# A change to a kernel

A Trainium2 kernel in raw Bass. Each change is traced through the code before it is run; then its result is given, and at the end why.

## The inputs

From the reference program:

~~~python
D_MODEL = 1024
BATCH = 1
SEQ = 512
DEPTH = 2
CHUNK = 64
N_MIXERS = 2
POOL_WINDOWS = (2, 4, 8, 16)
N_POOL_GROUPS = len(POOL_WINDOWS)
POOL_GROUP_DIM = D_MODEL // N_POOL_GROUPS
CONV_WIDTH = 3
D_FF = ((8 * D_MODEL // 3 + 255) // 256) * 256
N_SUB = 3
N_MOD = 3
RMS_EPS = 1e-6
N_POOL_LAYERS = (DEPTH + 1) // 2
N_CONV_LAYERS = DEPTH // 2
DEPTH_2 = 1
GRID_W = 64
CTX_LEN = 256
HEAD_DIM = 128
N_Q_HEADS = 8
N_KV_HEADS = 2
Q_PER_KV = N_Q_HEADS // N_KV_HEADS
Q_BLOCK = 128
ROPE_THETA = 10000.0
GLA_HEADS = 4
GLA_DK = D_MODEL // (2 * GLA_HEADS)
GLA_DV = D_MODEL // GLA_HEADS
GLA_GATE_RANK = 16
GLA_GATE_NORM = 16.0
GLA_CHUNK = 64
D_FF_2 = 4 * D_MODEL
EPS = 1e-6
IN_SIZES = (
    N_KV_HEADS * HEAD_DIM,
    N_KV_HEADS * HEAD_DIM,
    GLA_HEADS * GLA_DK,
    GLA_HEADS * GLA_DV,
    GLA_GATE_RANK,
    GLA_GATE_RANK,
    N_Q_HEADS * HEAD_DIM,
    GLA_HEADS * GLA_DK,
    GLA_HEADS * GLA_DV,
    D_MODEL,
    D_MODEL,
)
N_CTX_GROUPS = 6
def setup_inputs(seed=0):
    out = dict(first_inputs(seed))
    for name, value in second_inputs(seed + 1).items():
        if name != "x":
            out[name + "_2"] = value
    return out
def setup_inputs(seed=0):
    import zlib
    import numpy as np
    out = dict(_drawn_inputs(seed))
    spreads = {}
    factors = {'ctx_2': 3.956,
     'c_ctx_2': 3.236,
     'norm1_2': 8.0,
     'q_norm_2': 8.0,
     'k_norm_2': 8.0,
     'w_gk_fwd_2': 5.098,
     'b_gk_fwd_2': 22.434,
     'w_gk_bwd_2': 4.707,
     'b_gk_bwd_2': 21.472,
     'gla_norm_2': 23.188,
     'norm2_2': 16.267}
    for name, (base, spread) in spreads.items():
        noise = np.random.default_rng([zlib.crc32(name.encode()), seed]).standard_normal(out[name].shape)
        drawn = base * np.exp(spread * noise) if base else spread * noise
        out[name] = jnp.asarray(drawn.astype(out[name].dtype))
    for name, factor in factors.items():
        out[name] = (out[name] * factor).astype(out[name].dtype)
    return out
~~~

## The kernel

This version passes the check below. Parts that the changes do not touch are left out, as marked.

~~~python
from contextlib import ExitStack
import numpy as np
import concourse.bass as bass
from concourse import mybir
P = 128
D = 1024
KD = D // P
T = 512
TC = 256
TA = T + TC
F = 2816
FH = F // P // 2
# ... lines 13 to 36 left out
VEC_ROWS = {}
# ... lines 38 to 49 left out
FFN_UNITS = 2 * (IN_UNITS + OUT_UNITS)
U_FFN = [0, FFN_UNITS + 1, 2 * FFN_UNITS + 1, 3 * FFN_UNITS + 1 + 16]
U_POOL = FFN_UNITS
U_CONV = 3 * FFN_UNITS + 1
# ... lines 54 to 96 left out
class At:
# ... lines 98 to 104 left out
    def v(self):
        return self.base if self.i is None else self.i * self.stride + self.base
# ... lines 107 to 113 left out
def wait(eng, sem, at):
    assert at.base > 0 or at.i is None
    if at.base > 0:
        eng.wait_ge(sem, at.v)
def at(n):
    return At(n)
# ... lines 120 to 133 left out
def build(nc, ins, out):
    ctx_ = ExitStack()
    with ctx_:
        def sb(name, shape, dt=F32):
            return ctx_.enter_context(nc.sbuf_tensor(name, shape, dt))
# ... lines 139 to 142 left out
        W_RAW = [sb(f"w_raw{s}", [P, FULL]) for s in range(2)]
        W_HI = [sb(f"w_hi{s}", [P, FULL], F32R) for s in range(2)]
        W_LO = [sb(f"w_lo{s}", [P, FULL], F32R) for s in range(2)]
        X = sb("x_res", [P, KD, T])
        H_HI = sb("h_hi", [P, KD, TA], F32R)
        H_LO = sb("h_lo", [P, KD, TA], F32R)
        IDENT = sb("ident", [P, P])
        ONES_D = sb("ones_d", [P, 2])
        ONES = sb("ones", [P, P])
        ONES_HD = sb("ones_hd", [P, 1])
        EPS_C = sb("eps_c", [P, 1])
        VECS = sb("vecs", [P, NVT * P])
        COND = sb("cond", [P, 24])
# ... lines 156 to 162 stand in the diff
        FLEX = sb("flex", [P, FLEX_KB * 256])
        FLEX0 = nc.sbuf_base - FLEX_KB * 1024
        def view(name, kb, shape, dt=F32):
            return nc.alloc_sbuf_tensor_at(name, shape, dt, offset=FLEX0 + int(kb * 1024))
        G_HI = view("g_hi", 0, [P, FH, T], F32R)
        G_LO = view("g_lo", 22, [P, FH, T], F32R)
        ADA = [view(f"ada{h}", 44 + 6 * h, [P, 1536]) for h in range(2)]
        ADA_FIRST = ADA + [view(f"ada_first{n}", 20 + 6 * n, [P, 1536]) for n in range(4)]
# ... lines 171 to 176 stand in the diff
        PH = view("pool_h", 0, [P, KD, T])
        PS_A = view("pool_a", 16, [P, 2, T])
        PS_B = view("pool_b", 20, [P, 2, T])
        EDGE = view("pool_edge", 24, [P, 4, 16])
        U_T = [view(f"conv_u{s}", 32 + 3 * s, [P, T + 2]) for s in range(2)]
# ... lines 182 to 236 left out
        BANK = [PS[:, b * T:(b + 1) * T] for b in range(8)]
# ... lines 238 to 252 left out
        mod_done = sem("mod_done")
# ... lines 254 to 262 left out
        sq_made = sem("sq_made")
        sq_summed = sem("sq_summed")
# ... lines 265 to 267 left out
        diag_made = sem("diag_made")
        rb_made = sem("rb_made")
        xr_made = sem("xr_made")
        h_made = sem("h_made")
        h_hi_made = sem("h_hi_made")
        h_ready = sem("h_ready")
# ... lines 274 to 308 left out
        out_sem = sem("out_written")
        def vec(name, n=0):
            return VECS[:, VEC_ROWS[name][0] + n:VEC_ROWS[name][0] + n + 1]
        def vecs(name, a, b):
            return VECS[:, VEC_ROWS[name][0] + a:VEC_ROWS[name][0] + b]
# ... lines 314 to 319 stand in the diff
        EARLY = {OUT_UNITS - 2: range(5), OUT_UNITS - 1: (5, 6)}
        H_BASE = {0: 0, 2: 8, 3: 16, 4: 24, 5: 32, 7: 40, 8: 56}
        MOD_READ = {g: g + 1 for g in range(6)} | {6: 8, 7: 9}
        MOD_DONE = {g: 2 * g + 2 for g in range(6)} | {6: 15, 7: 17}
        block = ctx_.enter_context(nc.Block())
        @block.sync
        def _(sp):
# ... lines 327 to 338 left out
            sp.dma_start(IDENT[:], ins["t_ident"]).then_inc(tab_landed, 16)
            def unit(u, kt, width, *src):
                wait(sp, lo_done, u - 1)
# ... lines 342 to 350 left out
            def ffn(f):
# ... lines 352 to 354 left out
                for half in range(2):
                    base = U_FFN[f] + half * (IN_UNITS + OUT_UNITS)
# ... lines 357 to 376 left out
            sp.wait_ge(evac_done, U_POOL)
# ... lines 378 to 439 left out
        def _(pool):
            nc.gpsimd.memset(ONES[:], 1.0).then_inc(const_ready, 1)
            nc.gpsimd.memset(ONES_D[:, 0:1], 1.0 / D)
            nc.gpsimd.memset(ONES_D[:, 1:2], 1.0 / DV)
            nc.gpsimd.memset(ONES_HD[:], 1.0 / HD).then_inc(const_ready, 1)
            nc.gpsimd.memset(EPS_C[:], EPS).then_inc(const_ready, 1)
            nc.gpsimd.memset(ACC[:], 0.0).then_inc(acc_cleared, 1)
            def ada(g, k):
                w, col = ada_view(g)
                for h in range(2):
                    wait(pool, ada_used[h], k + 8 * g)
# ... lines 451 to 463 left out
        def _(act):
            def split_hi(u):
                act.wait_ge(landed[u.slot], (u.half().times(32) + 32).v)
                wait(act, pe_done, u - 1)
                n = unit_size(u.base)
                nc.scalar.copy(W_HI[u.slot][:, 0:n], W_RAW[u.slot][:, 0:n]).then_inc(hi_done, 1)
# ... lines 470 to 489 stand in the diff
                for half in range(2):
                    base = U_FFN[f] + half * (IN_UNITS + OUT_UNITS)
                    def in_unit(j):
                        u = j + base
                        if half or j.i is not None or j.base:
                            split_hi(u + 1)
                        act.wait_ge(pe_done, (u + 1).v)
                        wait(act, evac_done, u - 1)
                        nc.scalar.activation(SA[u.slot][:], BANK[2 * u.slot][:], ACT.Silu).then_inc(silu_made, 1)
                    def out_unit(m):
                        split_hi(m + (base + IN_UNITS + 1))
                        if half and m.i is None and m.base >= OUT_UNITS - 2:
# ... lines 502 to 507 left out
            for k in range(KD):
                act.wait_ge(x_turned, k + 1)
                nc.scalar.copy(X[:, k, :], BANK[k % 4][:]).then_inc(x_made, 1)
            act.wait_ge(const_ready, 3)
            squares(0, lambda k: act.wait_ge(x_made, k + 1))
            split_hi(at(0))
            split_hi(at(1))
# ... lines 515 to 538 stand in the diff
                    split_hi(u + 1)
                act.wait_ge(pe_done, (u + 1).v)
                wait(act, evac_done, u - 1)
                nc.scalar.copy(C_T[u.slot][:], BANK[2 * u.slot][:]).then_inc(cv_c, 1)
            each(act, 8, 2, 0, cv_unit)
# ... lines 544 to 552 stand in the diff
            root(7)
            h_hi(7, 6)
            for k in range(KD):
                act.wait_ge(c_turned, 2 * (k // 2) + 2)
                nc.scalar.copy(C_X[:, k, :], BANK[k // 2][:, TC * (k % 2):TC * (k % 2 + 1)]).then_inc(c_made, 1)
            for k in range(KD):
                act.wait_ge(c_made, k + 1)
                wait(act, csq_summed, at(k - 1))
                nc.scalar.activation(SG[k % 2][:, 0:TC], C_X[:, k, :], ACT.Square).then_inc(csq_made, 1)
            act.wait_ge(cms_made, 1)
            nc.scalar.activation(STAT[:, 0:2], BANK[7][:, 0:2], ACT.Sqrt, bias=EPS_C[:]).then_inc(crt_made, 1)
            for k in range(KD):
                act.wait_ge(ch_made, k + 1)
                nc.scalar.copy(H_HI[:, k, T:TA], SG[k % 2][:, 0:TC]).then_inc(h_hi_made, 1)
            split_hi(at(U_LR + 1))
# ... lines 568 to 573 left out
            with act.Fori(0, GH_ // 2) as i:
                for s in range(2):
                    hd, u = At(s, i, 2), At(U_G + 3 * s, i, 6)
                    split_hi(u + 1)
                    for d in range(2):
                        zd = hd.times(2) + (d + 1)
                        bias = VECS[:, bass.ds((hd + VEC_ROWS[("b_gk_fwd_2", "b_gk_bwd_2")[d]][0]).v, 1)]
                        act.wait_ge(z_made, zd.v)
                        nc.scalar.activation(T1[:], WIDE[6], ACT.Identity, bias=bias).then_inc(z_out, 1)
# ... lines 583 to 585 left out
                        nc.scalar.activation(T2[:], T2[:], ACT.Ln, bias=1.0).then_inc(z_ln, 1)
# ... lines 587 to 590 left out
                        if d == 0:
                            split_hi(u + 2)
                        act.wait_ge(kdt_t, zd.v)
                        nc.scalar.copy(KDT[:].rearrange("p c t -> p (c t)"), WIDE[6]).then_inc(kdt_made, 1)
                        if d == 0:
                            split_hi(u + 3)
# ... lines 597 to 603 left out
                    for e in range(2):
                        nc.scalar.copy(O_N[e], BANK[pb + e][:]).then_inc(o_cp, 1)
# ... lines 606 to 608 left out
                    nc.scalar.activation(STAT[:, 0:4], BANK[6][:, 0:4], ACT.Sqrt, bias=EPS_C[:]).then_inc(o_rt, 1)
# ... lines 610 to 614 left out
            nc.scalar.activation(STAT[:, 0:12], BANK[6][:, 0:12], ACT.Sqrt, bias=EPS_C[:]).then_inc(k_rt, 1)
            split_hi(at(U_V + 1))
            with act.Fori(0, NKV) as kv:
                for ui in range(2):
# ... lines 619 to 629 left out
                    nc.scalar.activation(STAT[:, 0:8], BANK[6][:, 0:8], ACT.Sqrt, bias=EPS_C[:]).then_inc(q_rt, 1)
# ... lines 631 to 647 left out
            for k in range(KD):
                nc.scalar.copy(A_HI[:, k, :], AT_T[:, k, :]).then_inc(a_hi_made, 1)
            for k in range(KD):
                nc.scalar.copy(L_HI[:, k, :], O_T[:, k, :]).then_inc(a_hi_made, 1)
# ... lines 652 to 660 left out
            for k in range(KD):
                nc.scalar.copy(H_HI[:, k, 0:T], Y[:, k, :]).then_inc(y_hi_made, 1)
# ... lines 663 to 666 left out
            def quarter(q, last=False):
                for j in range(4):
# ... lines 669 to 672 left out
                    for m in range(2):
                        nc.scalar.activation(SA[m][:], BANK[2 * u.slot + m][:], ACT.Relu).then_inc(relu_made, 1)
                for j in range(4):
                    if not (last and j == 3):
                        split_hi(q.times(8) + (U_MLP + 5 + j))
# ... lines 678 to 680 left out
            for c in range(4):
                act.wait_ge(row_t, c + 1)
                nc.scalar.copy(X_ROWS[:, c, :], PS[:, 2 * T * (c % 2):2 * T * (c % 2 + 1)]).then_inc(out_made, 1)
        @block.vector
        def _(dve):
            def split_lo(u):
                dve.wait_ge(hi_done, (u + 1).v)
                n = unit_size(u.base)
                nc.vector.tensor_tensor(W_LO[u.slot][:, 0:n], W_RAW[u.slot][:, 0:n],
                                        W_HI[u.slot][:, 0:n].bitcast(F32), ALU.subtract).then_inc(lo_done, 1)
            def ada(g, k):
                for h in range(2):
# ... lines 693 to 695 left out
                    wait(dve, ada_used[h], k + 8 * g)
                    acc = ACC[:, 1536 * h:1536 * (h + 1)]
                    cond = 0 if g < 6 else 8
                    if g == 6:
                        n = 1536 if h == 0 else 512
                        acc_c = ACC_C[:, 1536 * h:1536 * h + n]
                        nc.vector.scalar_tensor_tensor(acc_c, ADA[h][:, 0:n], COND[:, bass.ds((k + 16).v, 1)],
                                                       acc_c, ALU.mult, ALU.add)
                    nc.vector.scalar_tensor_tensor(acc, ADA[h][:], COND[:, bass.ds((k + cond).v, 1)],
                                                   acc, ALU.mult, ALU.add).then_inc(ada_used[h], 1)
            def modulation(g):
                bias = vecs("ada_b", 24 * g, 24 * g + 24) if g < 6 else vecs("b_ada_2", 24 * (g - 6), 24 * (g - 6) + 24)
                gain = vecs("norm_g", 8 * g, 8 * g + 8) if g < 6 else vecs(("norm1_2", "norm2_2")[g - 6], 0, 8)
                dve.wait_ge(mod_summed, g + 1)
                m = MODS[:, 24 * g:24 * g + 24]
                nc.vector.tensor_tensor(m, BANK[7][:, 0:24], bias, ALU.add).then_inc(mod_read, 1)
                if g == 6:
                    nc.vector.tensor_tensor(MODS[:, 192:208], BANK[7][:, 24:40], bias[:, 0:16], ALU.add).then_inc(mod_read, 1)
                dve.wait_ge(mod_read, MOD_READ[g])
                nc.vector.scalar_tensor_tensor(GAIN[:, 8 * g:8 * g + 8], m[:, 8:16], 1.0, gain, ALU.add, ALU.mult).then_inc(mod_done, 1)
                gate = GATE[:, 8 * g:8 * g + 8]
                if g in FFN_NORM:
                    nc.vector.tensor_scalar(gate, m[:, 16:24], 0.5, None, ALU.mult).then_inc(mod_done, 1)
                elif g == 1:
                    nc.vector.tensor_tensor(gate, m[:, 16:24], vecs("pool_scale", 0, 8), ALU.mult).then_inc(mod_done, 1)
                else:
                    nc.vector.tensor_copy(gate, m[:, 16:24]).then_inc(mod_done, 1)
                if g == 6:
                    nc.vector.scalar_tensor_tensor(GAIN[:, 64:72], MODS[:, 200:208], 1.0, gain, ALU.add, ALU.mult).then_inc(mod_done, 1)
# ... lines 725 to 742 stand in the diff
                nc.vector.scalar_tensor_tensor(dst, X[:, k, :], gain, BANK[5][:], ALU.mult, ALU.mult).then_inc(xr_made, 1)
# ... lines 744 to 760 stand in the diff
                x = X[:, mm, :].rearrange("p a t -> p (a t)")
                return nc.vector.scalar_tensor_tensor(x, bank[:], GATE[:, bass.ds((m + 8 * gate).v, 1)], x, ALU.mult, ALU.add)
            def ffn(f):
                for half in range(2):
                    g = FFN_GROUPS[f][half]
                    base = U_FFN[f] + half * (IN_UNITS + OUT_UNITS)
                    q0 = (2 * f + half) * FH
                    def in_unit(j):
                        u, q = j + base, j + q0
                        if half or j.i is not None or j.base:
                            split_lo(u + 1)
                        if g is not None and j.i is not None:
                            ada(g, j - 2)
                        dve.wait_ge(silu_made, (q + 1).v)
                        nc.vector.tensor_tensor(GT[u.slot][:], SA[u.slot][:], BANK[2 * u.slot + 1][:], ALU.mult).then_inc(evac_done, 1)
                        dve.wait_ge(evac_done, (u + 1).v)
                        tile = lambda b: b[:, bass.ds(j.v, 1), :].rearrange("p a t -> p (a t)")
                        nc.vector.tensor_copy(tile(G_HI), GT[u.slot][:]).then_inc(g_hi_made, 1)
                        dve.wait_ge(g_hi_made, (q + 1).v)
                        nc.vector.tensor_tensor(tile(G_LO), GT[u.slot][:], tile(G_HI).bitcast(F32), ALU.subtract).then_inc(g_ready, 1)
                    each(dve, IN_UNITS, 2, 1, in_unit)
                    def out_unit(m):
                        u = m + (base + IN_UNITS)
                        split_lo(u + 1)
                        if half and m.i is None and m.base >= OUT_UNITS - 2:
                            square_sums(FFN_NEXT[f], EARLY[m.base])
                        dve.wait_ge(pe_done, (u + 1).v)
                        add_branch(m, BANK[2 * u.slot], FFN_NORM[f]).then_inc(evac_done, 1)
                        if g is not None and m.i is None and m.base == 1:
# ... lines 790 to 793 left out
            square_sums(0)
            dve.wait_ge(cond_ready, 1)
            dve.wait_ge(acc_cleared, 1)
            for n in range(2 * KD):
                k, h = n // 2, n % 2
                dve.wait_ge(first_landed[n % 6], 16 * (n // 6 + 1))
                wait(dve, ada_used[h], at(k))
                acc = ACC[:, 1536 * h:1536 * (h + 1)]
                nc.vector.scalar_tensor_tensor(acc, ADA_FIRST[n % 6][:], COND[:, k:k + 1], acc, ALU.mult, ALU.add).then_inc(ada_used[h], 1)
            split_lo(at(0))
            split_lo(at(1))
# ... lines 805 to 812 stand in the diff
                normed(1, k, PH[:, k, :], GAIN[:, 8 + k:9 + k])
                dve.wait_ge(xr_made, KD + k + 1)
                nc.vector.tensor_scalar(PH[:, k, :], PH[:, k, :], MODS[:, 24 + k:25 + k], None, ALU.add).then_inc(h_made, 1)
            dve.wait_ge(tab_landed, 32)
# ... lines 817 to 823 stand in the diff
                    nc.vector.tensor_copy(dst[:, :, 0:s], src[:, :, 0:s]).then_inc(pool_step, 1)
                    steps += 1
                    dve.wait_ge(pool_step, steps)
                    src, dst = dst, (PS_B if dst is PS_A else PS_A)
                    s *= 2
                for a in range(2):
                    nc.vector.tensor_tensor(src[:, a, 0:w], src[:, a, 0:w], EDGE[:, gi, 0:w], ALU.mult).then_inc(pool_step, 1)
                steps += 2
                dve.wait_ge(pool_step, steps)
                for a in range(2):
                    nc.vector.scalar_tensor_tensor(PH[:, 2 * gi + a, :], src[:, a, :], 1.0 / w, PH[:, 2 * gi + a, :],
                                                   ALU.mult, ALU.subtract).then_inc(pool_mixed, 1)
                for k in (2 * gi, 2 * gi + 1):
# ... lines 837 to 842 stand in the diff
                else:
                    dve.wait_ge(pe_done, U_POOL + 1)
                for a in range(2):
                    last = add_branch(at(2 * gi + a), BANK[2 * (gi % 2) + a], 1)
                last.then_inc(pool_added if gi < 3 else evac_done, 1)
            norm_split(2, 2, U_FFN[1] + 1)
            ffn(1)
            norm_split(3, 3, U_FFN[2] + 1, (KD - 1,))
            ffn(2)
            norm_split(4, 4, U_CONV + 1, (KD - 1,))
            for s in range(2):
                nc.vector.memset(U_T[s][:, 0:2], 0.0).then_inc(cv_zero, 1)
            def cv_unit(j):
                u = j + U_CONV
                uu = U_T[u.slot]
                if j.i is not None or j.base:
                    split_lo(u + 1)
# ... lines 860 to 867 left out
                nc.vector.scalar_tensor_tensor(cv, uu[:, 1:T + 1], tap(1), cv, ALU.mult, ALU.add).then_inc(cv_2, 1)
                dve.wait_ge(cv_2, (j + 1).v)
                nc.vector.scalar_tensor_tensor(cv, uu[:, 2:T + 2], tap(2), cv, ALU.mult, ALU.add).then_inc(cv_3, 1)
            each(dve, 8, 2, 0, cv_unit)
            dve.wait_ge(cv_3, 8)
            def b_unit(j):
                u = j + (U_CONV + 8)
                split_lo(u + 1)
                dve.wait_ge(pe_done, (u + 1).v)
                for a in range(2):
                    m = j.times(2) + a
                    tile = lambda b: b[:, bass.ds(m.v, 1), :].rearrange("p a t -> p (a t)")
                    mul = nc.vector.tensor_tensor(GT[a][:], BANK[2 * u.slot + a][:], tile(CV), ALU.mult)
                    mul.then_inc(cz_made, 1)
                    dve.wait_ge(cz_made, (m + 1).v)
                    if a == 1:
                        nc.vector.tensor_copy(tile(Z_HI), GT[a][:]).then_inc(evac_done, 1)
                        dve.wait_ge(evac_done, (u + 1).v)
                    else:
                        nc.vector.tensor_copy(tile(Z_HI), GT[a][:]).then_inc(z_hi_made, 1)
                        dve.wait_ge(z_hi_made, (j + 1).v)
                    nc.vector.tensor_tensor(tile(Z_LO), GT[a][:], tile(Z_HI).bitcast(F32), ALU.subtract).then_inc(z_ready, 1)
            each(dve, 4, 0, 0, b_unit)
            def out_pair(j):
                u = j + (U_CONV + 12)
                split_lo(u + 1)
                if j.i is None and j.base == 3:
                    square_sums(5, range(6))
                dve.wait_ge(pe_done, (u + 1).v)
                for a in range(2):
                    last = add_branch(j.times(2) + a, BANK[2 * u.slot + a], 4)
                last.then_inc(evac_done, 1)
# ... lines 900 to 906 stand in the diff
            norm_split(7, 6)
            for k in range(KD):
                dve.wait_ge(csq_made, k + 1)
                if k == 0:
                    nc.vector.tensor_copy(SSQ[:, 0:TC], SG[0][:, 0:TC]).then_inc(csq_summed, 1)
                else:
                    dve.wait_ge(csq_summed, k)
                    nc.vector.tensor_tensor(SSQ[:, 0:TC], SSQ[:, 0:TC], SG[k % 2][:, 0:TC], ALU.add).then_inc(csq_summed, 1)
# ... lines 915 to 917 left out
            for c in range(2):
                nc.vector.tensor_scalar(DIAG[:, c, :], IDENT[:], STAT[:, 2 + c:3 + c], None, ALU.mult).then_inc(cdiag_made, 1)
            dve.wait_ge(crb_made, 1)
            def ctx_lo(k):
                dve.wait_ge(h_hi_made, H_BASE[7] + KD + k + 1)
                nc.vector.tensor_tensor(H_LO[:, k, T:TA], SG[k % 2][:, 0:TC], H_HI[:, k, T:TA].bitcast(F32),
                                        ALU.subtract).then_inc(h_ready, 1)
            for k in range(KD):
                nc.vector.tensor_tensor(GT[k % 2][:, 0:TC], C_X[:, k, :], BANK[6][:, 0:TC], ALU.mult).then_inc(cxr_made, 1)
                dve.wait_ge(cxr_made, k + 1)
                nc.vector.tensor_scalar(SG[k % 2][:, 0:TC], GT[k % 2][:, 0:TC], GAIN[:, 64 + k:65 + k],
                                        MODS[:, 192 + k:193 + k], ALU.mult, ALU.add).then_inc(ch_made, 1)
# ... lines 930 to 932 left out
            split_lo(at(U_LR + 1))
# ... lines 934 to 939 left out
            def decays(hd, d):
# ... lines 941 to 946 left out
                nc.vector.scalar_tensor_tensor(T1[:], T1[:], 0.0, T2[:], ALU.min, ALU.subtract).then_inc(g_made, 1)
                dve.wait_ge(g_made, zd.v)
                if d == 0:
                    nc.vector.tensor_tensor_scan(b[:, 0:T], KEEP[:], T1[:, 0:T], 0.0, ALU.mult, ALU.add)
                    nc.vector.tensor_tensor_scan(b[:, T:TA], KEEP[:, 0:TC], T1[:, T:TA], 0.0, ALU.min, ALU.add).then_inc(b_made, 1)
                else:
                    nc.vector.tensor_tensor_scan(b[:, T - 1::-1], KEEP[:], T1[:, T - 1::-1], 0.0, ALU.mult, ALU.add)
                    nc.vector.tensor_tensor_scan(b[:, TA - 1:T - 1:-1], KEEP[:, 0:TC], T1[:, TA - 1:T - 1:-1], 0.0, ALU.min, ALU.add).then_inc(b_made, 1)
                dve.wait_ge(b_made, zd.v)
                end = CH - 1 if d == 0 else 0
                nc.vector.tensor_tensor(t2x, bx[:, :, end:end + 1].broadcast_to([P, NC_, CH]), bx, ALU.subtract)
                end = TA - 1 if d == 0 else T
                nc.vector.tensor_tensor(T2[:, T:TA], b[:, end:end + 1].broadcast_to([P, TC]), b[:, T:TA], ALU.subtract).then_inc(kd_arg, 1)
# ... lines 960 to 963 left out
            def states(hd, d, pb):
# ... lines 965 to 967 left out
                for n, c in enumerate(order):
                    if n == 0:
                        nc.vector.tensor_copy(ST[d][:, c, :], PS[:, pb * T + 3 * DV:pb * T + 4 * DV]).then_inc(st_made, 1)
                    else:
# ... lines 972 to 974 left out
                        nc.vector.scalar_tensor_tensor(ST[d][:, c, :], ST[d][:, before, :], T1[:, col:col + 1],
                                                       PS[:, pb * T + (n - 1) * DV:pb * T + n * DV], ALU.mult, ALU.add).then_inc(st_made, 1)
            def levels(hd):
                lv0 = hd.times(len(LEVELS))
                def level_d(n):
# ... lines 980 to 990 left out
                    nc.vector.tensor_tensor(e_qk[:, :, :, sz:2 * sz], b[:, :, :, sz:2 * sz], mid, ALU.subtract).then_inc(lv_d, 1)
# ... lines 992 to 1074 left out
            for h in range(NKV):
# ... lines 1076 to 1078 left out
                nc.vector.tensor_tensor(KR[:, h, 0:T], KR[:, h, 0:T], TQ[h][:], ALU.add).then_inc(k_made, 1)
# ... lines 1080 to 1082 left out
                nc.vector.tensor_tensor(K_LO[:, h, :], KR[:, h, :], K_HI[:, h, :].bitcast(F32), ALU.subtract).then_inc(k_ready, 1)
            split_lo(at(U_V + 1))
            with dve.Fori(0, NKV) as kv:
                for ui in range(2):
# ... lines 1087 to 1101 left out
                    for m in range(2):
# ... lines 1103 to 1106 left out
                        nc.vector.tensor_tensor(QX[m][:], QX[m][:], TQ[m][:], ALU.add).then_inc(q_sum, 1)
# ... lines 1108 to 1110 left out
                        nc.vector.tensor_tensor(Q_LO[m][:], QX[m][:], Q_HI[m][:].bitcast(F32), ALU.subtract).then_inc(q_made, 1)
                    for m in range(2):
                        a = At(2 * ui + m, kv, 4)
                        def bias(c):
# ... lines 1115 to 1134 left out
            for k in range(KD):
                dve.wait_ge(a_hi_made, k + 1)
                nc.vector.tensor_tensor(A_LO[:, k, :], AT_T[:, k, :], A_HI[:, k, :].bitcast(F32), ALU.subtract).then_inc(a_ready, 1)
            dve.wait_ge(a_ready, KD)
            for k in range(KD):
                dve.wait_ge(a_hi_made, KD + k + 1)
                nc.vector.tensor_tensor(L_LO[:, k, :], O_T[:, k, :], L_HI[:, k, :].bitcast(F32), ALU.subtract).then_inc(a_ready, 1)
            with dve.Fori(0, KD) as i:
# ... lines 1143 to 1152 left out
                nc.vector.tensor_tensor(y, y, SGB[1][:], ALU.add).then_inc(evac_done, 1)
            for k in range(KD):
                dve.wait_ge(y_hi_made, k + 1)
                nc.vector.tensor_tensor(H_LO[:, k, 0:T], Y[:, k, :], H_HI[:, k, 0:T].bitcast(F32), ALU.subtract).then_inc(y_ready, 1)
# ... lines 1157 to 1167 left out
            def quarter(q, last_one=False):
                for j in range(4):
                    u = q.times(8) + (U_MLP + j)
                    split_lo(u + 1)
                    for m in range(2):
# ... lines 1173 to 1175 left out
                        mul = nc.vector.tensor_tensor(GT[m][:], SA[m][:], BANK[2 * u.slot + m], ALU.mult)
# ... lines 1177 to 1182 left out
                        nc.vector.tensor_copy(G_HI[:, t, :], GT[m][:]).then_inc(m_hi_made, 1)
                        dve.wait_ge(m_hi_made, n.v)
                        nc.vector.tensor_tensor(G_LO[:, t, :], GT[m][:], G_HI[:, t, :].bitcast(F32), ALU.subtract).then_inc(m_ready, 1)
                for j in range(4):
                    u = q.times(8) + (U_MLP + 4 + j)
                    if not (last_one and j == 3):
                        split_lo(u + 1)
# ... lines 1190 to 1197 left out
        def _(pe):
            def products(u, kt, tiles, rhs_hi, rhs_lo, ready=None, banks=None, cols=T, bank_cols=0, first=True):
                if first:
                    pe.wait_ge(lo_done, (u + 1).v)
                    wait(pe, evac_done, u - 1)
                banks = banks or [BANK[2 * u.slot + m] for m in range(tiles)]
                n = kt * tiles * P
                hi = W_HI[u.slot][:, 0:n].rearrange("p (k m) -> p k m", k=kt)
                lo = W_LO[u.slot][:, 0:n].rearrange("p (k m) -> p k m", k=kt)
                for k in range(kt):
                    if ready:
                        ready(k)
                    for m in range(tiles):
# ... lines 1211 to 1218 left out
            def mod_sums(g):
                for h in range(2):
                    pe.wait_ge(ada_used[h], 8 * g + 8)
                wait(pe, mod_read, at(MOD_READ.get(g - 1, 0)))
                for t in range(24):
                    last = pe.matmul(BANK[7][:, t:t + 1], ACC[:, t * P:(t + 1) * P], ONES[:, 0:1], start=True, stop=True)
                if g == 6:
                    for t in range(16):
# ... lines 1227 to 1237 stand in the diff
                    g = FFN_GROUPS[f][half]
                    base = U_FFN[f] + half * (IN_UNITS + OUT_UNITS)
                    q0 = (2 * f + half) * FH
                    pe.wait_ge(lo_done, base + 1)
                    if half == 0:
                        pe.wait_ge(h_ready, H_BASE[FFN_NORM[f]] + 1)
                    def in_unit(j):
                        ready = None
                        if half == 0 and j.base == 0 :
                            ready = lambda k: pe.wait_ge(h_ready, H_BASE[FFN_NORM[f]] + k + 1)
                        products(j + base, KD, 2, h_part(H_HI), h_part(H_LO), ready).then_inc(pe_done, 1)
                    each(pe, IN_UNITS, 2, 1, in_unit)
                    def out_unit(m):
                        ready = (lambda k: pe.wait_ge(g_ready, q0 + k + 1)) if m.base == 0 else None
                        products(m + (base + IN_UNITS), FH, 1, h_part(G_HI), h_part(G_LO), ready).then_inc(pe_done, 1)
                        if g is not None and m.i is None and m.base == 1:
# ... lines 1254 to 1257 left out
            for t in range(NVT):
                n = min(P, NVEC - t * P)
                last = pe.transpose(BANK[6][:, t * P:t * P + n], V_ROWS[0:n, t, :], IDENT[0:n, 0:n])
            last.then_inc(vec_turned, 1)
            pe.wait_ge(in_landed, 16)
            for k in range(KD):
                wait(pe, x_made, at(k - 3))
                for c in range(4):
                    last = pe.transpose(BANK[k % 4][:, c * P:(c + 1) * P], X_ROWS[:, c, k * P:(k + 1) * P], IDENT[:])
# ... lines 1267 to 1273 left out
            pe.wait_ge(lo_done, U_POOL + 1)
            hi = W_HI[U_POOL % 2][:].rearrange("p (g k m) -> p g k m", g=4, k=2)
            lo = W_LO[U_POOL % 2][:].rearrange("p (g k m) -> p g k m", g=4, k=2)
            for gi in range(4):
                pe.wait_ge(p_ready, 2 * gi + 2)
                if gi >= 2:
                    pe.wait_ge(pool_added, gi - 1)
                for m in range(2):
                    dst = BANK[2 * (gi % 2) + m][:]
                    for k in range(2):
                        kk, cc = 2 * gi + k, slice(m * P, (m + 1) * P)
                        pe.matmul(dst, hi[:, gi, k, cc], H_HI[:, kk, 0:T], start=(k == 0), stop=False)
                        pe.matmul(dst, hi[:, gi, k, cc], H_LO[:, kk, 0:T], start=False, stop=False)
                        last = pe.matmul(dst, lo[:, gi, k, cc], H_HI[:, kk, 0:T], start=False, stop=(k == 1))
                last.then_inc(pool_mm if gi < 3 else pe_done, 1)
# ... lines 1289 to 1293 left out
            def cv_unit(j):
                ready = (lambda k: pe.wait_ge(h_ready, H_BASE[4] + k + 1)) if j.base == 0 else None
                products(j + U_CONV, KD, 2, h_part(H_HI), h_part(H_LO), ready).then_inc(pe_done, 1)
            each(pe, 8, 2, 0, cv_unit)
            each(pe, 4, 0, 0, lambda j: products(j + (U_CONV + 8), KD, 2, h_part(H_HI), h_part(H_LO)).then_inc(pe_done, 1))
            def out_pair(j):
                ready = (lambda k: pe.wait_ge(z_ready, k + 1)) if j.base == 0 else None
                products(j + (U_CONV + 12), KD, 2, h_part(Z_HI), h_part(Z_LO), ready).then_inc(pe_done, 1)
# ... lines 1302 to 1319 left out
            pe.wait_ge(h_ready, H_BASE[7] + 2 * KD)
# ... lines 1321 to 1330 left out
            def token_products(u, banks):
                pe.wait_ge(lo_done, (u + 1).v)
                wait(pe, evac_done, u - 1)
# ... lines 1334 to 1350 left out
            with pe.Fori(0, GH_ // 2) as i:
                for s in range(2):
# ... lines 1353 to 1384 left out
                    products(u + 2, KD, 2, h_part(H_HI), h_part(H_LO)).then_inc(pe_done, 1)
# ... lines 1386 to 1412 left out
                    pe.matmul(BANK[7], ONES[:], DIAG[:].rearrange("p c t -> p (c t)"), start=True, stop=True).then_inc(o_rb, 1)
# ... lines 1414 to 1437 left out
            with pe.Fori(0, NKV) as kv:
                for ui in range(2):
# ... lines 1440 to 1443 left out
                    products(u, KD, 2, h_part(H_HI), h_part(H_LO)).then_inc(pe_done, 1)
# ... lines 1445 to 1485 left out
            with pe.Fori(0, KD) as i:
                u = At(U_D, i, 2)
                products(u, KD, 2, h_part(H_HI), h_part(H_LO)).then_inc(pe_done, 1)
# ... lines 1489 to 1499 left out
            def out_pair(j):
                ready = (lambda k: pe.wait_ge(y_ready, k + 1)) if j.base == 0 else None
                products(j + U_WO, KD, 2, h_part(H_HI), h_part(H_LO), ready).then_inc(pe_done, 1)
            each(pe, 4, 0, 2, out_pair)
            norm(8)
            def quarter(q):
                for j in range(4):
                    ready = (lambda k: pe.wait_ge(h_ready, H_BASE[8] + k + 1)) if j == 0 else None
                    products(q.times(8) + (U_MLP + j), KD, 2, h_part(H_HI), h_part(H_LO), ready).then_inc(pe_done, 1)
# ... lines 1509 to 1515 left out
            for c in range(4):
                wait(pe, out_made, at(c - 1))
# ... lines 1518 to 1538 left out
~~~

## The check

Each version is built for the chip and then run in the instruction-level simulator with its race detector on. The run must end, and the outputs must be finite and agree with the reference within bounds. A version can fail by a data race, a semaphore race, a deadlock, NaN or inf, wrong values, a read of memory that it has not written, or a refusal by the build. The simulator fills memory that was never written with NaN and refuses most reads of bytes that still belong to an earlier tile.

## Change 1, to the kernel above

~~~diff
--- before.py
+++ after.py
@@ -156,7 +156,7 @@
         MODS = sb("mods", [P, 8 * 24 + 16])
         GAIN = sb("gain", [P, 9 * KD])
         GATE = sb("gate", [P, 8 * KD])
-        RSTD4 = sb("rstd4", [P, 8])
+        RSTD4 = sb("rstd4", [P, 12])
         DIAG = sb("diag", [P, 4, P])
         SSQ = sb("ssq", [P, T])
         FLEX_KB = 86
@@ -171,6 +171,7 @@
         ACC = view("ada_acc", 56, [P, 3 * D])
         SA = [view(f"silu_a{s}", 68 + 2 * s, [P, T]) for s in range(2)]
         GT = [view(f"g_t{s}", 72 + 2 * s, [P, T]) for s in range(2)]
+        NT = GT + SA
         ACC_C = view("ada_acc_ctx", 76, [P, 2 * D])
         X_ROWS = view("x_rows", 0, [P, 4, D])
         V_ROWS = view("vec_rows", 16, [P, NVT, P])
@@ -314,6 +315,7 @@
         def ada_view(g):
             w = ins["ada_w"][g // 3] if g < 6 else ins["w_ada_2"][0]
             return w.rearrange("(k p) m -> p k m", p=P), 3 * D * (g % 3)
+        SUMS = KD - 2
         FFN_GROUPS = [(1, 2), (3, 4), (5, 6), (7, None)]
         FFN_NORM = [0, 2, 3, 5]
         FFN_NEXT = [1, 3, 4, 6]
@@ -470,20 +472,21 @@
             def squares(r, ready, tiles=range(KD)):
                 for k in tiles:
                     ready(k)
-                    wait(act, sq_summed, at(KD * r + k - 1))
+                    if k >= 2:
+                        act.wait_ge(sq_summed, SUMS * r + max(k - 2, 1))
                     nc.scalar.activation((SA if r == 7 else GT)[k % 2][:], X[:, k, :], ACT.Square).then_inc(sq_made, 1)
+                if KD - 1 in tiles:
+                    nc.scalar.activation(RSTD4[:, 8:9], EPS_C[:], ACT.Sqrt)
             def root(r):
                 act.wait_ge(ms_made, r + 1)
                 nc.scalar.activation(RSTD4[:, 4:8], BANK[6][:, 0:4], ACT.Sqrt, bias=EPS_C[:]).then_inc(rt_made, 1)
-            def h_hi(r, g):
+            def h_hi(r, g, ahead=None):
                 for k in range(KD):
                     act.wait_ge(xr_made, KD * r + k + 1)
-                    if k >= 2:
-                        act.wait_ge(h_ready, H_BASE[r] + k - 1)
-                    nc.scalar.activation(SA[k % 2][:], GT[k % 2][:], ACT.Identity,
-                                         bias=MODS[:, 24 * g + k:24 * g + k + 1]).then_inc(h_made, 1)
-                    act.wait_ge(h_made, KD * (r - (r > 6)) + k + 1)
-                    nc.scalar.copy(H_HI[:, k, 0:T], SA[k % 2][:]).then_inc(h_hi_made, 1)
+                    nc.scalar.activation(H_HI[:, k, 0:T], NT[k % 4][:], ACT.Identity,
+                                         bias=MODS[:, 24 * g + k:24 * g + k + 1]).then_inc(h_hi_made, 1)
+                    if ahead is not None and k == 3:
+                        split_hi(at(ahead))
             def after_ffn(f):
                 return lambda k: act.wait_ge(evac_done, U_FFN[f] + FFN_UNITS - OUT_UNITS + k + 1)
             def ffn(f):
@@ -515,24 +518,21 @@
             root(0)
             h_hi(0, 0)
             ffn(0)
+            root(1)
             split_hi(at(U_POOL + 1))
-            root(1)
             for k in range(KD):
                 act.wait_ge(pool_mixed, k + 1)
                 nc.scalar.copy(H_HI[:, k, 0:T], PH[:, k, :]).then_inc(p_hi_made, 1)
             squares(2, lambda k: act.wait_ge(pool_added, k // 2 + 1) if k < 6 else
                     act.wait_ge(evac_done, U_POOL + 1))
-            split_hi(at(U_FFN[1] + 1))
             root(2)
-            h_hi(2, 2)
+            h_hi(2, 2, U_FFN[1] + 1)
             ffn(1)
-            split_hi(at(U_FFN[2] + 1))
             root(3)
-            h_hi(3, 3)
+            h_hi(3, 3, U_FFN[2] + 1)
             ffn(2)
-            split_hi(at(U_CONV + 1))
             root(4)
-            h_hi(4, 4)
+            h_hi(4, 4, U_CONV + 1)
             def cv_unit(j):
                 u = j + U_CONV
                 if j.i is not None or j.base:
@@ -544,9 +544,8 @@
             each(act, 4, 0, 0, lambda j: split_hi(j + (U_CONV + 9)))
             each(act, 4, 0, 2, lambda j: split_hi(j + (U_CONV + 13)))
             squares(5, lambda k: act.wait_ge(evac_done, U_CONV + 12 + k // 2 + 1))
-            split_hi(at(U_FFN[3] + 1))
             root(5)
-            h_hi(5, 5)
+            h_hi(5, 5, U_FFN[3] + 1)
             ffn(3)
             root(6)
             squares(7, lambda k: act.wait_ge(xr_made, KD * 6 + k + 1))
@@ -725,18 +724,19 @@
             def square_sums(r, tiles=range(KD)):
                 sq = SA if r == 7 else GT
                 for k in tiles:
-                    dve.wait_ge(sq_made, KD * r + k + 1)
-                    if k == 0:
-                        nc.vector.tensor_copy(SSQ[:], sq[0][:]).then_inc(sq_summed, 1)
-                    else:
-                        dve.wait_ge(sq_summed, KD * r + k)
+                    if k == 1:
+                        dve.wait_ge(sq_made, KD * r + 2)
+                        nc.vector.tensor_tensor(SSQ[:], sq[0][:], sq[1][:], ALU.add).then_inc(sq_summed, 1)
+                    elif 2 <= k < KD - 1:
+                        dve.wait_ge(sq_made, KD * r + k + 1)
+                        dve.wait_ge(sq_summed, SUMS * r + k - 1)
                         nc.vector.tensor_tensor(SSQ[:], SSQ[:], sq[k % 2][:], ALU.add).then_inc(sq_summed, 1)
             def rstd_diag(r):
                 dve.wait_ge(rt_made, r + 1)
                 nc.vector.reciprocal(RSTD4[:, 0:4], RSTD4[:, 4:8]).then_inc(rs_made, 1)
                 dve.wait_ge(rs_made, r + 1)
-                for c in range(4):
-                    nc.vector.tensor_scalar(DIAG[:, c, :], IDENT[:], RSTD4[:, c:c + 1], None, ALU.mult).then_inc(diag_made, 1)
+                nc.vector.tensor_tensor(DIAG[:], IDENT[:].rearrange("p (c t) -> p c t", c=1).broadcast_to([P, 4, P]),
+                                        RSTD4[:, 0:4].rearrange("p (c t) -> p c t", t=1).broadcast_to([P, 4, P]), ALU.mult).then_inc(diag_made, 1)
             def normed(r, k, dst, gain):
                 if k == 0:
                     dve.wait_ge(rb_made, r + 1)
@@ -744,17 +744,19 @@
             def norm_split(r, g, ahead=None, tiles=range(KD)):
                 def lo(k):
                     dve.wait_ge(h_hi_made, H_BASE[r] + k + 1)
-                    nc.vector.tensor_tensor(H_LO[:, k, 0:T], SA[k % 2][:], H_HI[:, k, 0:T].bitcast(F32),
-                                            ALU.subtract).then_inc(h_ready, 1)
+                    nc.vector.scalar_tensor_tensor(H_LO[:, k, 0:T], NT[k % 4][:], MODS[:, 24 * g + k:24 * g + k + 1],
+                                                   H_HI[:, k, 0:T].bitcast(F32), ALU.add, ALU.subtract).then_inc(h_ready, 1)
                 square_sums(r, tiles)
-                if ahead is not None:
-                    split_lo(at(ahead))
+                dve.wait_ge(mod_done, MOD_DONE[g])
                 rstd_diag(r)
-                dve.wait_ge(mod_done, MOD_DONE[g])
                 for k in range(KD):
-                    normed(r, k, GT[k % 2][:], GAIN[:, 8 * g + k:8 * g + k + 1])
+                    if k >= 4:
+                        dve.wait_ge(h_ready, H_BASE[r] + k - 3)
+                    normed(r, k, NT[k % 4][:], GAIN[:, 8 * g + k:8 * g + k + 1])
                     if k >= 1:
                         lo(k - 1)
+                    if ahead is not None and k == 5:
+                        split_lo(at(ahead))
                 lo(KD - 1)
             def add_branch(m, bank, gate):
                 mm = bass.ds(m.v, 1)
@@ -805,8 +807,6 @@
             modulation(0)
             norm_split(0, 0, None, ())
             ffn(0)
-            square_sums(1, (KD - 1,))
-            split_lo(at(U_POOL + 1))
             rstd_diag(1)
             dve.wait_ge(mod_done, MOD_DONE[1])
             for k in range(KD):
@@ -817,7 +817,7 @@
             steps = 0
             for gi, w in enumerate(POOL_WINDOWS):
                 h = PH[:, 2 * gi:2 * gi + 2, :]
-                dve.wait_ge(h_made, KD + 2 * gi + 2)
+                dve.wait_ge(h_made, 2 * gi + 2)
                 src, dst, s = h, PS_A, 1
                 while s < w:
                     nc.vector.tensor_tensor(dst[:, :, s:T], src[:, :, s:T], src[:, :, 0:T - s], ALU.add)
@@ -837,6 +837,7 @@
                     dve.wait_ge(p_hi_made, k + 1)
                     nc.vector.tensor_tensor(H_LO[:, k, 0:T], PH[:, k, :], H_HI[:, k, 0:T].bitcast(F32),
                                             ALU.subtract).then_inc(p_ready, 1)
+            split_lo(at(U_POOL + 1))
             for gi in range(4):
                 if gi < 3:
                     dve.wait_ge(pool_mm, gi + 1)
@@ -900,7 +901,6 @@
             each(dve, 4, 0, 2, out_pair)
             norm_split(5, 5, U_FFN[3] + 1, (6, 7))
             ffn(3)
-            square_sums(6, (KD - 1,))
             rstd_diag(6)
             for k in range(KD):
                 normed(6, k, X[:, k, :], vec("final_g", k))
@@ -1227,11 +1227,15 @@
                         last = pe.matmul(BANK[7][:, 24 + t:25 + t], ACC_C[:, t * P:(t + 1) * P], ONES[:, 0:1], start=True, stop=True)
                 last.then_inc(mod_summed, 1)
             def norm(r):
-                pe.wait_ge(sq_summed, KD * (r + 1))
+                pe.wait_ge(sq_summed, SUMS * (r + 1))
                 for c in range(4):
-                    last = pe.matmul(BANK[6][:, c:c + 1], SSQ[:, c * P:(c + 1) * P], ONES_D[:, 0:1], start=True, stop=True)
+                    pe.matmul(BANK[6][:, c:c + 1], SSQ[:, c * P:(c + 1) * P], ONES_D[:, 0:1], start=(c == 0), stop=False)
+                pe.wait_ge(sq_made, KD * (r + 1))
+                sq = (SA if r == 7 else GT)[(KD - 1) % 2]
+                for c in range(4):
+                    last = pe.matmul(BANK[6][:, c:c + 1], sq[:, c * P:(c + 1) * P], ONES_D[:, 0:1], start=False, stop=(c == 3))
                 last.then_inc(ms_made, 1)
-                pe.wait_ge(diag_made, 4 * (r + 1))
+                pe.wait_ge(diag_made, r + 1)
                 pe.matmul(BANK[5][:], ONES[:], DIAG[:].rearrange("p c t -> p (c t)"), start=True, stop=True).then_inc(rb_made, 1)
             def ffn(f):
                 for half in range(2):
~~~

### Trace

1. Hunks in order.
 - RSTD4 grows from 8 to 12 columns.
 - NT = [GT0, GT1, SA0, SA1] names existing views at 72, 74, 68 and 70 KiB. SUMS = 6.
 - `squares`: new `sq_summed` thresholds and a `Sqrt` into `RSTD4[:, 8:9]`.
 - `h_hi`: writes H_HI straight from NT, loses `h_made` and the `h_ready` wait, and takes `ahead`.
 - Act order: `split_hi` moves for the pool and for norms 2, 3, 4, 5.
 - `square_sums`: tiles 0 and 1 in one add, tile 7 not summed. DIAG becomes one instruction.
 - `norm_split`: four buffers, `lo` adds MODS, `split_lo` at k == 5, `mod_done` wait earlier.
 - DVE: no-op `square_sums` calls removed, pool `h_made` threshold drops by KD, `split_lo(U_POOL + 1)` moves.
 - PE `norm`: eight matmuls into BANK[6] columns 0..3, new `sq_made` wait, `diag_made` r+1.

2. Space. RSTD4 goes from 32 to 48 bytes per partition. FULL and NVT are left out, so the total cannot be formed; growth is at most a few tens of bytes. FLEX0 derives from `nc.sbuf_base`, so the views move with FLEX.

3. Sum counts. Per norm, `square_sums` increments for k=1 and k=2..6, which is 6 = SUMS. For r=1 the early calls give range(5) → k=1,2,3,4 and (5, 6) → 5,6. Norm 5 has range(6) → five, then (6, 7) → one. Norms 0, 2 and 7 take all tiles. PE waits `SUMS * (r + 1)`. The internal wait at k=2 is 6r+1 and at k=6 is 6r+5, each the previous increment. Counts agree.

4. Can act overwrite a square before it is summed? Tile k reuses buffer k%2, so tile k-2 must be consumed. Tiles 2 and 3 need sum 1, and max(0,1)=max(1,1)=1. Tile 4 needs sum 2; tile 7 needs sum 5. All match `max(k - 2, 1)`.

5. Tiles 0 and 1 no longer wait. Who last used GT? In an FFN, DVE reads GT for G_LO before `g_ready`, and out units follow on PE, so the `evac_done` wait in `after_ffn` covers it. For r=2, PE's new read of GT[1] from norm 1 ends before `ms_made`, and act passed `root(1)` first. For r=7 squares go to SA, last read by DVE in ffn(3), before `xr_made` 49. Lines 502 to 507 and 663 to 666 are left out, so the call sites for the FFN norms and r=8 are not visible.

6. The dummy `Sqrt`. It reads EPS_C, guarded by `const_ready` 3 before `squares(0)`. Nothing reads column 8. Repeated writes are by one engine whose queue the Trainium skill's PSUM page calls strict FIFO; between two of them act also waits on results that depend on its later `rt_made`. `root` writes 4:8, so there is no overlap.

7. PE accumulation. The first matmul has start at c=0 into BANK[6][:, 0:1]; c=1..3 have start=False. Do they add stale data? By the Trainium skill's "PSUM — Partial Sum Buffer", a first matmul clears the bits of the whole 2 KiB bank over the written quadrants, here all four, and a later one overwrites where the bit is clear. Columns 1..3 are overwritten and their bits set. The second pass, start=False, adds on all four. Each column is SSQ·1/D plus tile 7·1/D, the full sum. No other start into bank 6 sits between them.

8. Tile 7 operand: `sq = ...[(KD - 1) % 2]`, buffer 1, which is where tile 7's square went. `sq_made` 8(r+1) guards it. The next writer is `normed` at k=1 into GT[1] (r=7: k=3 into SA[1]), after `rb_made`, which follows on PE. For r=6, `normed` overwrites X; act's read of X tile 7 is ordered through `sq_made`, PE and `rb_made`. SSQ reuse is ordered by the same chain.

9. DIAG. IDENT as [P,1,P] broadcast to [P,4,P] and RSTD4[:, 0:4] as [P,4,1] broadcast likewise give DIAG[p,c,t] = I[p,t]·rstd[p,c]. Both are SBUF tensors starting at partition 0, legal for VectorE. `rs_made` precedes it. One increment per norm against `r + 1`; `cdiag_made` and the GLA counters are separate.

10. NT rotation. k=0..3 write GT0, GT1, SA0, SA1. k=4 waits `h_ready` base+1, which is lo(0); k=7 waits base+4, lo(3). lo(k) itself waited for `h_hi_made`, so act's read of the same buffer is over too. lo(0) was issued at k=1, so no self-wait blocks. SA at k=2, after an FFN: its last act write was met by `silu_made`, and DVE's own read of it by the `evac_done` wait that follows in `in_unit`.

11. Does the next stage overwrite SA or GT while lo(6) or lo(7) reads? Silu waits for `pe_done` of the first unit, whose `ready` waits on `h_ready` for k up to 7. cv_unit and the MLP's j == 0 have the same wait. In the context phase act writes SG straight after `h_hi(7, 6)`, and DVE then writes GT after its own lo(7). SG's address is left out; the context code uses SG and GT together, so these two must be distinct. Whether SG could lie on SA is not printed; the old act path left lo(6)'s and lo(7)'s SA reads equally unfenced at that point.

12. Values. H_HI = round(NT + MODS), and H_LO = (NT + MODS) − H_HI, with op0 add and op1 subtract in that order. H_HI stays F32R from ScalarE, as `copy` wrote it. MODS is ordered by `mod_done` for DVE and through `xr_made` for act. The modulations are issued earlier on DVE, so the earlier `mod_done` wait cannot block.

13. Deadlock by the moved splits. For norm 2, act does k=0..3, then split_hi(U_FFN[1]+1): `pe_done` ≥ U_FFN[1], met by the pool unit; the raw slot was freed by lo of U_POOL in ffn(0). DVE at k=5 first does lo(4), which needs act's k=4 after that split, then split_lo needs the same `hi_done`. Act needs only `xr_made` 4, whose DVE wait is lo(0). No cycle. Norms 3, 4, 5 need `pe_done` of the preceding unit, complete before the norm.

14. Pool. Act: root(1), split_hi(U_POOL+1), then p_hi. DVE: mixing, then split_lo(U_POOL+1), then the additions. `hi_done` for it comes before p_hi, on which DVE has already waited. PE's pool matmuls need `lo_done` U_POOL+1 only, the unit split in ffn(0). ffn(1)'s base unit is U_POOL+1, so its first `lo_done` is met and the order of increments is kept.

15. `h_made` is now incremented only by the pool loop, 8 times; the wait 2·gi+2 reaches 8. Act's waits on it vanished with its increments, and no printed wait keeps the old base.

16. Weighing: no fault followed from the printed lines. The riskiest access is PE's direct read of tile 7's square beside the split accumulation in bank 6. `pe.wait_ge(sq_made, KD * (r + 1))` and the later `rb_made` wait close the read, and the bank-wide clear closes the sums. What remains is the unseen norm 8 lines and view addresses. The forecast is a pass.

Verdict before the run: it passes the check (chance of passing: 84 in 100).

### Result

The version passed the check. It also gave the right result on a Trainium2 chip.

## Why change 1 passed

A near version failed with a data race:

~~~text
RaceCondition: Single-core race (core 0)
WRITE(g_t0_60) without proper synchronization with prior op READ(g_t0_60) which is DVE instruction #33, but this WRITE is only synchronized with DVE instructions through #31.
Prior Instruction I-3526 : DVE TensorScalarPtr wait:S[h_hi_made]>=1 out=[dt.float32r@h_lo_set:[[6144, 128], [1, 512]]] in=[dt.float32@g_t0_60_set:[[512, 128], [1, 512]], dt.float32@mods_set:[[208, 128], [1, 1]], dt.float32@h_hi_set:[[6144, 128], [1, 512]]] op0=AluOpType.add reverse0=False op1=AluOpType.subtract reverse1=False apply_transpose=False is_tensor_scalar_addr=False is_scalar_tensor_tensor=True is_tensor_tensor_scan=False negate_second_output=False  update:S[h_ready]++1
[cut]
~~~

From that version to this one:

~~~diff
--- before.py
+++ after.py
@@ -172,4 +172,5 @@
         SA = [view(f"silu_a{s}", 68 + 2 * s, [P, T]) for s in range(2)]
         GT = [view(f"g_t{s}", 72 + 2 * s, [P, T]) for s in range(2)]
+        NT = GT + SA
         ACC_C = view("ada_acc_ctx", 76, [P, 2 * D])
         X_ROWS = view("x_rows", 0, [P, 4, D])
@@ -483,5 +484,5 @@
                 for k in range(KD):
                     act.wait_ge(xr_made, KD * r + k + 1)
-                    nc.scalar.activation(H_HI[:, k, 0:T], GT[k % 2][:], ACT.Identity,
+                    nc.scalar.activation(H_HI[:, k, 0:T], NT[k % 4][:], ACT.Identity,
                                          bias=MODS[:, 24 * g + k:24 * g + k + 1]).then_inc(h_hi_made, 1)
                     if ahead is not None and k == 3:
@@ -744,5 +745,5 @@
                 def lo(k):
                     dve.wait_ge(h_hi_made, H_BASE[r] + k + 1)
-                    nc.vector.scalar_tensor_tensor(H_LO[:, k, 0:T], GT[k % 2][:], MODS[:, 24 * g + k:24 * g + k + 1],
+                    nc.vector.scalar_tensor_tensor(H_LO[:, k, 0:T], NT[k % 4][:], MODS[:, 24 * g + k:24 * g + k + 1],
                                                    H_HI[:, k, 0:T].bitcast(F32), ALU.add, ALU.subtract).then_inc(h_ready, 1)
                 square_sums(r, tiles)
@@ -750,5 +751,7 @@
                 rstd_diag(r)
                 for k in range(KD):
-                    normed(r, k, GT[k % 2][:], GAIN[:, 8 * g + k:8 * g + k + 1])
+                    if k >= 4:
+                        dve.wait_ge(h_ready, H_BASE[r] + k - 3)
+                    normed(r, k, NT[k % 4][:], GAIN[:, 8 * g + k:8 * g + k + 1])
                     if k >= 1:
                         lo(k - 1)
~~~

The tightest place is the reuse of the four temporaries in `norm_split`. Each `lo(k)` now reads `NT[k % 4]` itself, so DVE may not rewrite that buffer before its own earlier read has completed. At k=4 the write goes to GT[0], which lo(0) read. `if k >= 4: dve.wait_ge(h_ready, H_BASE[r] + k - 3)` waits for base+1, the increment of lo(0); at k=7 it waits for base+4, that of lo(3). Act's read of the same buffer is covered too, since each `lo` first waits for `h_hi_made`.

The near version lacked that wait and rotated over `GT[k % 2]`. The message names the read: `wait:S[h_hi_made]>=1`, in `g_t0`, out `h_lo`. That is lo(0) of norm 0, DVE #33. The write it reports was synchronized only through #31. It is not named; likely it is `normed` at k=2, issued directly after lo(0). The rule, that DVE program order does not order a read before a later write, comes from the message. The Trainium skill's VectorE page measures only same-engine read-after-write.

The new sum also holds: the first matmul's start clears bank 6's bits, later columns overwrite, and tile 7 adds after `sq_made`.

The trace in hindsight. The forecast was right. Step 10 decided it, by matching `h_ready` base+1 to lo(0) and base+4 to lo(3).

Step 8 is false for norm 1: "The next writer is `normed` at k=1 into GT[1]". There `normed` writes PH; the next GT[1] write is tile 1 of `squares(2)`, ordered by `root(1)`.

Step 10 is false for norm 7: "Its last act write was met by `silu_made`". `squares(7)` wrote SA last, under `sq_made`.

Step 11: "straight after `h_hi(7, 6)`" is false; eight C_X copies come between.

Step 13: "whose DVE wait is lo(0)" is false; lo(1) also precedes normed at k=3. There is still no cycle.

Steps 5, 11 and 16 leaned on left-out lines: call sites, SG's address, norm 8. The pass shows no fault there.

To carry over. When a fused operation makes an engine read a rotating temporary again, count the rotation and find the completion wait between that read and the same engine's next write to the buffer, rather than relying on program order.
